# A change to a kernel

A Trainium2 kernel in Tile. Each change is traced through the code before it is run; then its result is given, and at the end why.

## The inputs

From the reference program:

~~~python
D_MODEL = 1024
BATCH = 1
SEQ = 512
DEPTH = 1
N_MEM = 256
RET_HEADS = 4
RET_DV = D_MODEL // 2 // RET_HEADS
RET_DK = RET_DV // 2
RET_QK_W = RET_HEADS * RET_DK
RET_V_W = RET_HEADS * RET_DV
DIFF_HEADS = 4
DIFF_DH = D_MODEL // 2 // DIFF_HEADS // 2
DIFF_DV = 2 * DIFF_DH
DIFF_QK_W = DIFF_HEADS * 2 * DIFF_DH
DIFF_V_W = DIFF_HEADS * DIFF_DV
MIX_W = RET_V_W + DIFF_V_W
IN_COLS = 2 * RET_QK_W + 2 * RET_V_W + 2 * DIFF_QK_W + DIFF_V_W
XATTN_HEADS = 4
XATTN_DH = D_MODEL // XATTN_HEADS
D_FF = ((8 * D_MODEL // 3 + 127) // 128) * 128
RET_CHUNK = 128
Q_BLOCK = 128
ROPE_BASE = 10000.0
EPS = 1e-6
DEPTH_2 = 2
GRID_W = 64
NA_WIN_ROWS = 8
NA_WIN_COLS = 16
NA_HEADS = 16
NA_HEAD_DIM = D_MODEL // NA_HEADS
MLA_HEADS = 16
MLA_Q_RANK = 384
MLA_KV_RANK = 256
MLA_NOPE = 64
MLA_ROPE = 32
MLA_V = 64
PLE_DIM = 256
N_MIXERS = 2
N_A = (DEPTH_2 + 1) // 2
N_B = DEPTH_2 // 2
_drawn_inputs = setup_inputs
def setup_inputs(seed=0):
    out = dict(first_inputs(seed))
    for name, value in second_inputs(seed + 1).items():
        if name != "x":
            out[name + "_2"] = value
    return out
def setup_inputs(seed=0):
    import zlib
    import numpy as np
    out = dict(_drawn_inputs(seed))
    spreads = {}
    factors = {'ffn1_norm': 5.867,
     'mix_norm': 2.903,
     'ret_out_norm': 8.0,
     'diff_lq1': 8.0,
     'diff_lk1': 8.0,
     'diff_out_norm': 7.01,
     'xattn_norm': 8.0,
     'mem_norm': 8.0,
     'ffn2_norm': 8.0,
     'final_norm': 3.37,
     'norm_g_2': 4.945,
     'na_rpb_2': 8.0,
     'mla_q_norm_2': 8.0,
     'mla_kv_norm_2': 8.0,
     'ple_norm_2': 15.398,
     'diff_lk2': 6.276}
    for name, (base, spread) in spreads.items():
        noise = np.random.default_rng([zlib.crc32(name.encode()), seed]).standard_normal(out[name].shape)
        drawn = base * np.exp(spread * noise) if base else spread * noise
        out[name] = __import__('jax').numpy.asarray(drawn.astype(out[name].dtype))
    for name, factor in factors.items():
        out[name] = (out[name] * factor).astype(out[name].dtype)
    return out
~~~

## The kernel

This version passes the check below. Parts that the changes do not touch are left out, as marked.

~~~python
import heapq
import math
from contextlib import ExitStack, contextmanager
import numpy as np
import concourse.bass as bass
import concourse.tile as tile
from concourse import mybir
F32 = mybir.dt.float32
F32R = mybir.dt.float32r
AF = mybir.ActivationFunctionType
OP = mybir.AluOpType
AX = mybir.AxisListType
PSUM = bass.MemoryType.PSUM
P = 128
S = 512
D = 1024
KT = D // P
# ... lines 18 to 26 left out
GAINS = ("ffn1_norm", "mix_norm", "xattn_norm", "mem_norm", "ffn2_norm", "final_norm",
# ... lines 28 to 30 left out
class Pr:
    def __init__(self, done=False):
        self.done = done
# ... lines 34 to 42 left out
class Rows:
    def __init__(self, rbtag=None, psum=False):
        self.rs = self.rb = None
# ... lines 46 to 48 left out
class Norm(Rows):
    def __init__(self, b, gain, which):
        super().__init__()
        self.slack = SLACK[gain]
# ... lines 53 to 126 left out
class PairNorm(Norm):
# ... lines 128 to 164 left out
    def sums(self, i, room, delays):
        b, nc = self.b, self.b.nc
        one, two = slice(0, 256), slice(256, 512)
        y = self.x[i]
        g0, g1 = [self.g[:, q:q + 1] for q in (i, i + 4)]
        stt = nc.vector.scalar_tensor_tensor
        all_ = slice(0, 256)
        def a21():
            q = b.tmp((P, 256), tag="q")
            nc.scalar.activation(q, y[:, two], AF.Copy, scale=g0)
            return q
        def five():
            q = a21()
            def then():
                d = b.tmp((P, 256), tag="q")
                stt(d, self.x[i + 4][:, two], g1, q, OP.mult, OP.subtract)
                self.part(5, i, d, self.t[i], two, None, 0.3)
            b.ev(0.5, then)
        def six():
            q = [b.tmp((P, 256), tag="q") for _ in range(2)]
            d = self.op[5][i]
            stt(q[0], y[:, one], g0, b32(d.hi), OP.mult, OP.add)
            nc.vector.tensor_tensor(q[0], q[0], b32(d.lo), OP.add)
            self.part(6, i, q[0], room[i][0], all_, -1.0, 0.4)
            stt(q[1], self.x[i + 4][:, one], g1, q[0], OP.mult, OP.subtract)
            self.part(3, i, q[1], room[i][1], all_, -1.0, 0.8)
        def seven():
            q = a21()
            def then():
                d = b.tmp((P, 256), tag="q")
                stt(d, y[:, one], g0, q, OP.mult, OP.subtract)
                self.part(7, i, d, room[i][2], all_, None, 0.3)
            b.ev(0.5, then)
        b.ev(delays[0], lambda: (b.need(self.op[2][i].pr), five()))
        b.ev(delays[1], lambda: (b.need(self.op[5][i].pr), six()))
        b.ev(delays[2], seven)
class Builder:
    PSB = {"mm": 3, "sc": 2, "tp": 2, "av": 1}
    PSF = {"tp": 2, "mm": 2, "pp": 4}
# ... lines 204 to 214 left out
        self.bufs = {}
    def nm(self, s):
        self.uid += 1
        return f"{s}_{self.uid}"
    def now(self):
        return self.clock if self.in_event is None else self.in_event
# ... lines 221 to 225 left out
    def pop(self):
        t, _, fn, pr = heapq.heappop(self.heap)
        old, self.in_event = self.in_event, t if self.in_event is None else max(t, self.in_event)
        fn()
        pr.done = True
        then, pr.then = pr.then, []
        for f in then:
            self.parked -= 1
            f()
        self.in_event = old
    def when(self, pr, fn):
        if pr.done:
# ... lines 238 to 242 left out
    def pe(self, us):
        self.clock += us
        while self.heap and self.heap[0][0] <= self.clock:
            self.pop()
    def need(self, *prs):
        for pr in prs:
            while pr is not None and not pr.done:
                t = self.heap[0][0]
                self.pop()
                if self.in_event is None:
                    self.clock = max(self.clock, t)
    def drain(self):
        while self.heap:
            t = self.heap[0][0]
            self.pop()
            self.clock = max(self.clock, t)
    def fill(self, us):
        end = self.clock + us
        while self.filler is not None and self.clock < end:
# ... lines 262 to 264 left out
    def banks(self, psb):
        with self.tc.tile_pool(name="psp", bufs=1, space=PSUM, reuse_waits="tile") as self.psp:
            self.psb = psb
            if "pp" in psb:
# ... lines 269 to 271 left out
    def tmp(self, shape=(P, 512), dtype=F32, tag="t", bufs=None):
        return self.tp.tile(list(shape), dtype, tag=tag, name=self.nm(tag), bufs=bufs or self.bufs.get(tag, 2))
    def ps(self, tag="mm"):
# ... lines 275 to 281 left out
    def wload(self, i, between=None):
# ... lines 283 to 285 left out
        if chain is not None:
# ... lines 287 to 300 left out
        for c in self.halved(i, n):
            self.nc.sync.dma_start(raw[:, c], src[:, c])
            if between is not None:
# ... lines 304 to 320 left out
    def wsplit(self, i):
# ... lines 322 to 326 left out
        if chain is not None:
# ... lines 328 to 338 left out
        bufs = 1 if more else self.WSPLIT
        hi = pool.tile([P, 1024], F32R, tag="whi" + more, name=self.nm("whi"), bufs=bufs)
        lo = pool.tile([P, 1024], F32R, tag="wlo" + more, name=self.nm("wlo"), bufs=bufs)
        for c in self.halved(i, n):
            self.nc.scalar.activation(hi[:, c], raw[:, c], AF.Copy)
            def low(c=c):
                self.nc.vector.tensor_tensor(lo[:, c], raw[:, c], b32(hi[:, c]), OP.subtract)
                if chain is not None and chain[2] is not None:
# ... lines 347 to 350 left out
    def wget(self, pieces, chain=None):
# ... lines 352 to 354 left out
        if self.plan is None:
# ... lines 356 to 374 left out
    def mm3(self, out, lh, ll, rh, rl, start, stop, on=False):
# ... lines 376 to 389 left out
    def rstd_chain(self, acc, nt, d, out, pr, slack, more=None):
        nc = self.nc
        st = {}
        def a():
            st["ps"] = ps = self.ps("tp")
            if more is None:
# ... lines 396 to 404 left out
        def b():
            st["v"] = v = self.sm.tile([P, 4], F32, tag="rv", name=self.nm("rv"), bufs=2)
            s = st["ps"]
            if more is None:
# ... lines 409 to 411 left out
            self.ev(0.25 if more is not None else 0.25 + nt * P / 960, c)
        def c():
            out.rs = rs = self.sm.tile([P, 4], F32, tag="rs", name=self.nm("rs"), bufs=4)
            nc.gpsimd.tensor_tensor(rs[:, :nt], st["v"][:, :nt], self.mhalf[:, :nt], OP.pow)
# ... lines 416 to 419 left out
        def e():
            st["pb"] = pb = self.ps("tp")
            for i in range(nt):
                nc.tensor.transpose(pb[:, i * P:(i + 1) * P], out.rs[:, i:i + 1].to_broadcast([P, P]), self.ident)
# ... lines 424 to 436 left out
    def gemm_list(self, items, acts, nk=KT, late=0, first=2, tag="mm"):
        rest = list(items)
        if late:
# ... lines 440 to 442 left out
            pss = [self.ps(tag) for _ in two]
            for w, ps in zip(ws, pss):
# ... lines 445 to 452 left out
            for w, ps, (_, evac) in zip(ws, pss, two):
# ... lines 454 to 466 left out
    def available(self, pr):
        self.blocked = pr
        return pr is None or pr.done
    def proj(self, name, ys, xt, nxt, k0=0, nk=KT, scale=None, early=0, late=1, first=2, tag="mm"):
        nc = self.nc
        def item(m):
            def evac(ps):
                def add():
                    if scale is None:
# ... lines 476 to 478 left out
                    if nxt is not None:
# ... lines 480 to 495 left out
    def proj_early(self, name, ys, xt, early):
        def item(m):
            return lambda ps: self.ev(0.1, lambda: self.nc.vector.tensor_tensor(xt[m], xt[m], ps, OP.add))
        if early:
            yield from self.gate(lambda: all(y.pr.done for y in ys[:KT // 2]))
            yield from self.pairs(name, range(KT - early, KT), ys, 0, KT // 2, item)
    def vproj(self, name, cols, acts, ntok, dst, nk=KT, w=None):
        if w is None:
# ... lines 504 to 523 left out
    def split(self, hi, lo, src, delay=0.1, scale=None, pr=None, n=512):
        nc = self.nc
        pr = pr or Pr()
        def first():
            if scale is None:
# ... lines 529 to 531 left out
            self.ev(0.25 + n / 1200, second, pr)
        def second():
            if scale is None:
# ... lines 535 to 539 left out
    def stacked(self, mp, t, tag, moving, delay, pr):
# ... lines 541 to 546 left out
        def first():
            nc.scalar.activation(x[0][lo, :], t[lo, :], AF.Copy)
            nc.scalar.activation(x[1][hi, :], t[hi, :], AF.Copy)
            self.ev(1.15, second, None if moving else pr)
            if moving:
                self.ev(1.4, twice)
        def second():
# ... lines 554 to 576 left out
    def softmax(self, sp, bias=None, to=None):
# ... lines 578 to 582 left out
        def mx():
            if bias is None:
                nc.vector.tensor_reduce(st[:, 0:1], sp, AX.X, OP.max, negate=True)
            else:
                out["p"] = self.tmp((P, n), tag="p0") if to is None else to
                nc.vector.tensor_tensor_reduce(out["p"], sp, bias, -1.0, -NEG, OP.add, OP.min, st[:, 0:1])
            self.ev(0.25 + n / 960, ex)
        def ex():
            if bias is None:
# ... lines 592 to 606 left out
    def halves(self, t, hh, po, pr):
# ... lines 608 to 610 left out
        def first():
            nc.scalar.activation(t[r, :], po[o, :], AF.Copy)
            self.ev(0.7, second, pr)
        def second():
# ... lines 615 to 622 left out
    def silu(self, z, ps, n, pr):
        nc = self.nc
        def first():
            nc.vector.scalar_tensor_tensor(z, ps, 0.5, n.rb, OP.mult, OP.mult)
            self.ev(0.75, second)
        def second():
# ... lines 629 to 632 left out
    def ffn(self, pre, n, xt, nxt):
        nc, tc = self.nc, self.tc
        with tc.tile_pool(name="ffp", bufs=1) as self.tp:
# ... lines 636 to 638 left out
            plain = n.plain([self.tmp(dtype=F32R, tag="g") for _ in range(4)])
            for i in range(KT // 2):
                n.sums(i, room, (10.0 + 3.0 * i, 21.0 + 3.0 * i, 38.0 + 2.2 * i))
# ... lines 642 to 649 left out
            self.when(n.pr, lambda: nc.vector.tensor_scalar(nrs, n.rs, -1.0, None, OP.mult))
            hs = [Act(None, None, Pr()) for _ in range(FT)]
            add = OP.add
            def product(p, j, out, start=True, on=False, between=None):
# ... lines 654 to 657 left out
                for c in range(0, 4, nk):
# ... lines 659 to 671 left out
                    if between is not None:
# ... lines 673 to 691 left out
            def sums(dst, src):
                for i in range(2):
                    nc.vector.tensor_tensor(dst[i], src[i], dst[i], add)
            def silus(g, i0):
                self.need(n.pr)
                for i in range(2):
                    nc.scalar.activation(g[i], g[i], AF.Silu, scale=n.rs[:, i0 + i:i0 + i + 1])
# ... lines 699 to 703 left out
                for q in qs:
                    pt = self.ps("tp")
                    for i in range(4):
                        nc.tensor.transpose(pt[:, i * P:(i + 1) * P], h[i][:, q * P:(q + 1) * P], self.ident)
                        self.pe(0.11)
                    f = f0 + q
                    a = self.act("y", f % 8)
                    hs[f].hi, hs[f].lo = a.hi, a.lo
                    self.split(a.hi, a.lo, pt, 0.1, pr=hs[f].pr)
            def down(f0, nk):
                self.run(self.proj(pre + "_w_down", hs[f0:f0 + nk], xt, None, f0, nk, 0.5, late=0))
            def two(tag):
                return [self.ps(tag) for _ in range(2)]
            a = two("pp") + two("pp")
            first(a)
            h, done = [], Pr()
            def first_hidden(outs=a):
                self.need(n.pr)
                for i, o in enumerate(outs):
                    t = self.tmp(tag="u")
                    r = n.rs[:, i:i + 1]
                    nc.scalar.activation(t[:, :256], o[:, :256], AF.Silu, scale=r)
                    nc.vector.scalar_tensor_tensor(t[:, 256:], o[:, 256:], r, t[:, :256], OP.mult, OP.mult)
                    h.append(t[:, 256:])
            self.ev(0.0, first_hidden, done)
            before = 0, h, done
            self.nsplit = 0
            for j in range(1, 6):
                if j == 5:
                    self.apart = self.wi + 14
                x1, x5, x2, x3 = [], [], [], []
                done = Pr()
                def back(half):
                    turned((2 * half, 2 * half + 1), *before)
                def one_(between=None):
                    a = two("mm" if j == 1 else "pp")
                    product(1, j, a, between=between)
                    self.ev(0.1, lambda x=x1: copies(x, a, "g"))
                    return a
                def five(between=None):
                    e = two("pp")
                    product(5, j, e, between=between)
# ... lines 746 to 754 stand in the diff
                    e, pr = five()
                    a = one_(back)
                if j == 2:
                    down(0, 6)
                if j == 4:
                    down(6, 8)
                product(3, j, e, False, True)
                ordered.close()
                product(6, j, a, False, True)
                self.ev(0.1, lambda a=a, x=x2: copies(x, a, "u"))
                o = two("pp" if j == 1 else "mm")
                product(2, j, o)
                def half(o=o, e=e, x=x1, u=x2):
                    sums(x, o)
                    sums(u, e)
                    self.ev(0.7, lambda: silus(x, 0))
                    self.ev(1.4, lambda: hidden(u, x, 0))
                self.ev(0.1, half)
                product(7, j, a, False, True)
                def more(a=a, x=x3, u=x5):
                    copies(x, a, "g")
                    sums(u, a)
                self.ev(0.1, more)
                o = two("pp" if j == 1 else "mm")
                product(4, j, o)
                def rest(o=o, x=x3, u=x5, done=done):
                    for i in range(2):
                        nc.vector.tensor_tensor(x[i], o[i], x[i], add)
                    self.ev(0.7, lambda: silus(x, 2))
                    self.ev(1.4, lambda: hidden(u, x, 2), done)
                self.ev(0.1, rest)
                before = 4 * j - 2, Both(x2, x5), done
            self.ahead = (1, 2)
            g = self.proj(pre + "_w_down", hs[14:22], xt, nxt, 14, 8, 0.5, late=4, first=3, tag="pp")
            for _ in range(8):
                next(g)
            turned((0, 1), *before)
            for _ in range(4):
                next(g)
            turned((2, 3), *before)
            self.run(g)
            self.settle(nxt)
    def mix(self, n, xt, nxt):
        nc, tc = self.nc, self.tc
        with tc.tile_pool(name="mixp", bufs=1) as mp:
# ... lines 800 to 841 left out
            def g_v(key, c0):
# ... lines 843 to 845 left out
                def dst(i, ps):
                    self.need(n.pr)
                    prs.append(self.split(vh[:, i, :], vl[:, i, :], ps, 0.1, n.rs[:, i:i + 1], n=256))
# ... lines 849 to 934 left out
            def head_norm(po, done, sl):
                nz = Rows(psum=True)
                pr = Pr()
                def e1():
                    sq = self.tmp()
                    nc.scalar.activation(sq, po, AF.Square)
                    o = self.tmp(tag="o")
                    nc.scalar.activation(o, po, AF.Copy)
                    pr.then.append(lambda: done(o, nz.rb))
                    self.parked += 1
                    self.ev(0.7, lambda: self.rstd_chain(sq, 4, P, nz, pr, sl))
                self.ev(0.1, e1)
            steps = [(h, j) for h in range(4) for j in range(4)]
            A, PO = {}, {}
# ... lines 949 to 972 left out
            def ret_av(h, j):
                hi, lo, pr = A.pop((h, j, "a"))
                vh, vl, prs = R[f"rv{h // 2}"]
                self.need(pr, *prs)
                if j == 0:
                    PO[h] = self.ps("av")
                hc = slice((h % 2) * P, (h % 2) * P + P)
                self.mm3(PO[h][:, j * P:], vh[:, j, hc], vl[:, j, hc], hi, lo, j == 0, j == 3)
                if j == 3:
                    def done(o, hrb):
                        s, prs_ = R.pop(f"g{h}")
# ... lines 984 to 990 left out
                    head_norm(PO.pop(h), done, SLACK["ret"])
# ... lines 992 to 999 left out
            T, PTR = {}, {}
            PT = [[mp.tile([P, 4, 256], F32R, tag=t, name=self.nm("pt"), bufs=2) for t in ("pqh", "pql")]
# ... lines 1002 to 1005 left out
            def dif_s(h, i):
# ... lines 1007 to 1015 left out
                ss, pp = [None, None], [None, None]
                T[h, i] = pp, pr
                for c in range(2):
# ... lines 1019 to 1026 left out
                    def e2(c):
                        p = pp[c] = self.tmp(tag=f"p{c}")
# ... lines 1029 to 1034 left out
                    nc.vector.reciprocal(st[:, 2:3], st[:, 1:2])
                    nc.vector.reciprocal(st[:, 6:7], st[:, 5:6])
                    nc.vector.tensor_scalar(st[:, 7:8], st[:, 6:7], lam[:, 3:4], None, OP.mult)
                    self.ev(0.3, e4)
                def e4():
                    p = pp[1]
                    nc.gpsimd.tensor_tensor(p[:, :nn], p[:, :nn], st[:, 7:8].to_broadcast([P, nn]), OP.mult)
                    self.ev(0.3 + nn * 0.0021, e5, pr)
                def e5():
                    nc.vector.scalar_tensor_tensor(pp[0][:, :nn], pp[0][:, :nn], st[:, 2:3], pp[1][:, :nn],
                                                   OP.mult, OP.add)
            def dif_t(h, i):
                pp, pr = T.pop((h, i))
                self.need(pr)
                half, b = divmod(i, 2)
                if b == 0:
                    PTR[h, half] = []
                ah, al = PT[half]
                prs = PTR[h, half]
                pt = self.ps("tp")
                for j in range(i + 1):
                    nc.tensor.transpose(pt[:, j * P:(j + 1) * P], pp[0][:, j * P:(j + 1) * P], self.ident)
                    self.pe(0.11)
                pv = pt[:, :P * (i + 1)].rearrange("p (j q) -> p j q", q=P)
                c = slice(b * P, (b + 1) * P)
                prs.append(self.split(ah[:, :i + 1, c], al[:, :i + 1, c], pv, 0.1, n=P * (i + 1)))
            def dif_av(h, half):
                ah, al = PT[half]
                prs = PTR.pop((h, half))
                vh, vl, pv = R[f"dv{h // 2}"]
                self.need(*prs, *pv)
                if half == 0:
                    PO[h] = self.ps("av")
                po = PO[h]
                nk = 2 * half + 2
                hc = slice(h % 2 * P, h % 2 * P + P)
                for j in range(nk):
                    self.mm3(po[:, half * 256:half * 256 + 256], vh[:, j, hc], vl[:, j, hc],
                             ah[:, j, :], al[:, j, :], j == 0, j == nk - 1)
                if half == 1:
                    def done(o, hrb):
                        nc.vector.scalar_tensor_tensor(o, o, dg[:, h:h + 1], hrb, OP.mult, OP.mult)
                        if h >= 2:
# ... lines 1078 to 1084 stand in the diff
                    dif_s(*steps[x])
                self.fill(FILL["dif"][0][x // 4])
                if LT <= x < len(steps) + LT:
                    dif_t(*steps[x - LT])
                self.fill(FILL["dif"][1][x // 4])
                if x >= LA and steps[x - LA][1] % 2 == 1:
                    h, i = steps[x - LA]
                    dif_av(h, i // 2)
            self.finish()
    def finish(self):
        for x in self.filler:
            if x == "blocked":
                self.need(self.blocked)
        self.filler = None
    def run(self, gen):
        for x in gen:
            if x == "blocked":
                self.need(self.blocked)
    def xattn(self, n, mn, xt, nxt):
        nc, tc = self.nc, self.tc
        with tc.tile_pool(name="xap", bufs=1) as mp:
            self.tp = mp
            self.bufs = {"t": 3, "p0": 4}
            g = self.gains["mem_norm"]
            mt = mp.tile([P, KT, 2, NM], F32R, name="memr")
            acc = mp.tile([P, NM], F32, name="macc")
            macts = []
            mz = Rows("mrb")
            mpr = Pr()
            mems = [mp.tile([P, MEMK, NM], F32, tag="ptl", name=self.nm("mem"), bufs=2) for _ in range(0, KT, MEMK)]
            for k, m in enumerate(mems):
                nc.gpsimd.dma_start(m, self.dr["memT"][:, k * MEMK:(k + 1) * MEMK, :])
            for k in range(KT):
                mem = mems[k // MEMK][:, k % MEMK, :]
                a = Act(mt[:, k, 0, :], mt[:, k, 1, :], Pr())
                gk = g[:, k:k + 1]
                nc.scalar.activation(a.hi, mem, AF.Copy, scale=gk)
                if k == 0:
                    nc.scalar.activation(acc, mem, AF.Square)
                else:
                    sq = mp.tile([P, NM], F32, tag="msq", name=self.nm("msq"), bufs=2)
                    nc.scalar.activation(sq, mem, AF.Square)
                    nc.vector.tensor_tensor(acc, acc, sq, OP.add)
                nc.vector.scalar_tensor_tensor(a.lo, mem, gk, b32(a.hi), OP.mult, OP.subtract)
                a.pr.done = True
                macts.append(a)
            self.ev(1.0, lambda: self.rstd_chain(acc, 2, D, mz, mpr, SLACK["mem"]))
# ... lines 1132 to 1136 left out
            def g_kv(h):
# ... lines 1138 to 1153 left out
                def dst(i, ps):
                    pr = Pr()
                    prs.append(pr)
                    self.when(mpr, lambda: self.split(vh[:, i, :], vl[:, i, :], ps, 0.0, mz.rs[:, i:i + 1], pr=pr,
# ... lines 1158 to 1195 left out
            T, PT = {}, {}
# ... lines 1197 to 1207 left out
            def t_(h, i):
                out, pr = T.pop((h, i))
# ... lines 1210 to 1215 left out
                    PT["ps"] = self.ps("tp")
# ... lines 1217 to 1225 left out
            def av(h):
                hi, lo, prs = PT.pop(h)
# ... lines 1228 to 1248 left out
    def pproj(self, i, pp, raw, prr):
        nc = self.nc
        nc.gpsimd.dma_start(raw, self.dr["pT"][i])
        pacts = []
        for k in range(2):
            a = Act(prr[k][:, 0, :], prr[k][:, 1, :])
            a.pr = self.split(a.hi, a.lo, raw[:, k, :], 0.0)
            pacts.append(a)
        def g():
            for q in range(2):
                w = self.wget([x for m in range(4) for x in self.wcol(f"ple_w_proj{i}", 4 * q + m, 0, 2)])
                for m in range(4):
                    ps = self.ps()
                    yield from self.gemm(ps, w, m * 256, pacts, 2)
                    self.ev(0.1, lambda j=4 * q + m, ps=ps: nc.scalar.activation(pp[j], ps, AF.Copy, scale=0.5))
        return g()
    def final1(self, n, xt, x2, pp):
        nc, tc = self.nc, self.tc
        with tc.tile_pool(name="fnp", bufs=1) as mp:
            self.tp = mp
            self.bufs = {"frb": 1}
            gen = self.pproj(0, pp, mp.tile([P, 2, 512], F32, name="ppT"),
# ... lines 1271 to 1283 left out
    def ple_item(self, i, m, n, xt, pp, added):
        nc = self.nc
        def evac(ps, c=slice(0, 512)):
# ... lines 1287 to 1294 left out
            def e3():
                nc.vector.scalar_tensor_tensor(t[:, c], t[:, c], 1.0, pp[m][:, c], OP.add, OP.mult)
# ... lines 1297 to 1300 left out
    def ple(self, n, xt, pp, nxt):
        with self.tc.tile_pool(name="plep", bufs=1) as self.tp:
            self.bufs = {"t": 4}
            self.run(self.gemm_list([self.ple_item(0, m, n, xt, pp, lambda m, c, us: nxt.add(xt[m], m, us))
                                     for m in range(KT)], n.acts, late=LATE["ple"]))
            self.settle(nxt)
    def ple_final(self, n, xt, pp, mp):
# ... lines 1308 to 1310 left out
        halves = (slice(0, 256), slice(256, 512))
        o = {c.start: [mp.tile([P, 4, 256], F32, tag=t, name=self.nm("out"), bufs=2) for t in ("pth", "ptl")]
             for c in halves}
        last, summed = {c.start: Pr() for c in halves}, {c.start: Pr() for c in halves}
        sq7 = {}
        def added(m, c, us):
            cs = [h for h in halves if h.start >= c.start and h.stop <= c.stop]
# ... lines 1318 to 1323 left out
                    if m == KT - 1:
                        sq7[c.start] = t
                        self.ev(0.4, lambda: None, last[c.start])
                    else:
                        self.ev(0.4, lambda: add(t))
                for h in cs:
                    nc.scalar.activation(o[h.start][m // 4][:, m % 4, :], xt[m][:, h], AF.Copy, scale=g[:, m:m + 1])
            def add(t):
                (nc.vector if m >= KT - 2 else nc.gpsimd).tensor_tensor(acc[:, c], acc[:, c], t[:, c], OP.add)
                if m == KT - 2:
                    self.ev(0.4, lambda: None, summed[c.start])
            self.ev(us, sq)
        def sums(c):
            ps = self.ps("tp")
            v, rs = [self.sm.tile([P, 4], F32, tag=t, name=self.nm(t), bufs=n) for t, n in (("rv", 2), ("rs", 4))]
            self.need(summed[c.start])
            for i in range(2):
                nc.tensor.matmul(ps[:, i:i + 1], acc[:, c][:, i * P:i * P + P], self.ones, start=True, stop=True)
            self.need(last[c.start])
            for i in range(2):
                nc.tensor.matmul(ps[:, 2 + i:3 + i], sq7[c.start][:, c][:, i * P:i * P + P], self.ones,
                                 start=True, stop=True)
            self.pe(0.7)
            nc.vector.tensor_scalar(v[:, 2:4], ps[:, 0:2], 1.0 / D, EPS, OP.mult, OP.add)
            nc.vector.scalar_tensor_tensor(v[:, 0:2], ps[:, 2:4], 1.0 / D, v[:, 2:4], OP.mult, OP.add)
            nc.gpsimd.tensor_tensor(rs[:, :2], v[:, 0:2], self.mhalf[:, :2], OP.pow)
            return rs
        def turned(c, rs, tags, engines):
            for q, (tag, e) in enumerate(zip(tags, engines)):
                h, i = q // 2, q % 2
                ps = self.ps(tag)
                for k in range(4):
                    nc.tensor.transpose(ps[:, k * P:k * P + P], o[c.start][h][:, k, i * P:i * P + P], self.ident)
                t = self.ap.tile([P, 512], F32, tag=f"xh{q + c.start // 64}", name=self.nm("tok"), bufs=1)
                if e is nc.scalar:
                    nc.scalar.activation(t, ps, AF.Copy, scale=rs[:, i:i + 1])
                else:
                    nc.vector.tensor_scalar(t, ps, rs[:, i:i + 1], None, OP.mult)
                tok = c.start + i * P
                nc.sync.dma_start(self.dr["out"][tok:tok + P, h * 512:h * 512 + 512], t)
        items = [self.ple_item(1, m, n, xt, pp, added) for m in range(KT)]
        self.run(self.gemm_list(items[:KT - 2], n.acts, late=LATE["ple"]))
# ... lines 1366 to 1379 stand in the diff
    def settle(self, n):
        while n.k < KT:
            self.pop()
    def na(self, n, xt, nxt):
        nc, tc = self.nc, self.tc
        with tc.tile_pool(name="nap", bufs=1) as mp:
            self.tp = mp
            self.bufs = {"t": 2, "p0": 3, "z": 2, "o": 1}
            pm = [mp.tile([P, 384], F32, name=f"pm{i}") for i in range(2)]
            PT = [[mp.tile([P, 3, 256], F32R, name=f"pt{c}{half}") for c in range(2)] for half in range(2)]
            self.zeroed([t for z in [self.act("y", k) for k in (6, 7)] for t in (z.hi, z.lo)])
            for t in pm:
                nc.vector.memset(t, 0.0)
            for half, (j, c) in enumerate(((2, 0), (0, P))):
                for t in PT[half]:
                    nc.scalar.activation(t[:, j, c:c + P], pm[half][:, 0:P], AF.Copy)
            acts = n.acts
            ys = [Act(None, None, Pr()) for _ in range(KT)]
            V, QK, Z, BT = {}, {}, {}, {}
            def g_v(g):
                v = [mp.tile([P, 512], F32R, tag=f"v{i}", name=self.nm("v"), bufs=2) for i in range(4)]
                v = [t.rearrange("p (h d) -> p h d", d=P) for t in v]
                prs = []
                def dst(i, ps):
                    self.need(n.pr)
                    a = ps.rearrange("p (h d) -> p h d", d=64)
                    prs.append(self.split(v[i][:, :, 0:64], v[i][:, :, 64:128], a, 0.1, n.rs[:, i:i + 1], n=256))
                c0 = 2 * D + g * 256
                yield from self.vproj("na_w_in", range(c0, c0 + 256), acts, 4, dst)
                V[g] = v, prs
            def g_qk(p, late=0):
                out = {}
                pr = [Pr(), Pr()]
                def item(c, tag, pr, scale):
                    def evac(ps):
                        def e1():
                            t = self.tmp()
                            nc.vector.scalar_tensor_tensor(t, ps, scale, n.rb, OP.mult, OP.mult)
                            out[tag] = self.stacked(mp, t, tag, tag == "mv", 0.75, pr)
                        self.when(n.pr, e1)
                    return self.wcol("na_w_in", c), evac
                yield from self.gemm_list([item(8 + p, "mv", pr[1], 1.0), item(p, "st", pr[0], 0.125)], acts, late=late)
# ... lines 1422 to 1450 left out
            T, PTR, PO, O = {}, {}, {}, {}
# ... lines 1452 to 1470 left out
            def t_(p, hh, i):
                out, pr = T.pop((p, hh, i))
# ... lines 1473 to 1487 left out
            def av(p, hh, half):
                prs = PTR.pop((p, hh, half))
# ... lines 1490 to 1492 left out
                if half == 0:
                    PO[p, hh] = self.ps("av")
                po = PO[p, hh]
                for j in range(3):
                    for c, pp in enumerate(PT[half]):
                        nc.tensor.matmul(po[:, half * 256:half * 256 + 256], vv[j + half], pp[:, j, :],
                                         start=j == 0 and c == 0, stop=j == 2 and c == 1)
                        self.pe(0.107)
                if half == 1:
# ... lines 1502 to 1504 left out
                    self.halves(o, hh, PO.pop((p, hh)), prs[hh])
                    if hh == 1:
                        require(Z, p)
                        z, prz = Z.pop(p)
# ... lines 1509 to 1526 left out
    def mla(self, n, xt, nxt):
        nc, tc = self.nc, self.tc
        with tc.tile_pool(name="mlp", bufs=1) as mp:
# ... lines 1530 to 1551 left out
            pp = []
# ... lines 1553 to 1566 left out
            def g_lat(which, c0, nt, g, room, late=0):
# ... lines 1568 to 1573 left out
                def item(m):
                    def evac(ps):
# ... lines 1576 to 1578 left out
                        def e2():
                            nonlocal acc
                            if m == 0:
                                acc = self.nrm.tile([P, 512], F32, tag="acc", name=self.nm("lacc"), bufs=1)
                                nc.scalar.activation(acc, room[m], AF.Square)
                                prs[m].done = True
# ... lines 1585 to 1588 left out
                        def e3(sq):
                            nc.vector.tensor_tensor(acc, acc, sq, OP.add)
                            prs[m].done = True
                            if m == nt - 1:
                                self.ev(0.75, lambda: self.rstd_chain(acc, 4, nt * P, nz, pr, SLACK["lat"]))
                                self.ev(2.8 + sum(SLACK["lat"]), e4)
# ... lines 1595 to 1645 left out
                vcols = [128 * (4 * g4 + hd) + 64 + e for hd in range(4) for e in range(64)]
                prs = []
                def dst(i, ps):
                    a = ps.rearrange("p (h d) -> p h d", d=64)
                    prs.append(self.split(v[i][:, :, 0:64], v[i][:, :, 64:128], a, 0.1, n=256))
                yield from self.vproj("mla_w_kvb", vcols, ckv, 4, dst, 2)
                V[g4] = v, prs
            def g_qk(p):
                qcols = [96 * (2 * p + hd) + e for hd in range(2) for e in range(64)]
                kcols = [128 * (2 * p + hd) + e for hd in range(2) for e in range(64)]
                w = self.wget([("mla_w_qb", k * P, qcols) for k in range(3)]
                              + [("mla_w_kvb", k * P, kcols) for k in range(2)])
                pq = self.ps()
                yield from self.gemm(pq, w, 0, cq, 3)
                qt = mp.tile([P, 2, 512], F32R, tag="qt", name=self.nm("qt"), bufs=1)
                pr1 = self.split(qt[:, 0, :], qt[:, 1, :], pq, 0.1, sc)
                pk = self.ps()
                yield from self.gemm(pk, w, 384, ckv, 2)
                kt = mp.tile([P, 2, 512], F32R, tag="kt", name=self.nm("kt"), bufs=1)
                pr2 = self.split(kt[:, 0, :], kt[:, 1, :], pk, 0.1)
                QK[p] = qt, kt, pr1, pr2
            def g_z(p):
                def evac(ps):
                    pr = Pr()
                    if p in (2, 3):
                        z = self.ap.tile([P, 512], F32, tag=free[4 + p], name=self.nm("z"), bufs=1)
                    else:
                        z = self.tmp(tag="z")
                    Z[p] = z, pr
                    self.silu(z, ps, n, pr)
                return self.gemm_list([(self.wcol("mla_w_in", range(672 + p * P, 672 + p * P + P)), evac)], acts)
            def prep():
                two = mp.tile([P, 4, 256], F32, tag="ptl", name=self.nm("room"), bufs=2)
                two = two.rearrange("p (a b) t -> p a (b t)", b=2)
                yield from g_lat(0, 0, 3, qg, [self.tmp(tag="p0") for _ in range(3)], late=LATE["mla0"])
                yield from g_lat(1, 3, 2, kg, [two[:, 0, :], two[:, 1, :]])
                yield from g_kpe()
                yield from g_z(0)
                yield from g_z(1)
                yield from g_qp(0)
                yield from g_qk(0)
                yield from g_v(0)
                yield from g_z(2)
# ... lines 1689 to 1699 stand in the diff
                    if p == 2:
                        yield from g_v(2)
# ... lines 1702 to 1710 stand in the diff
                yield from second
                yield from self.proj_early("mla_w_out", ys, xt, EARLY["mla"])
                yield from self.proj("mla_w_out", ys, xt, nxt, early=EARLY["mla"], late=LATE["mla"])
            def require(d, h):
                while h not in d:
                    if next(self.filler) == "blocked":
                        self.need(self.blocked)
            self.filler = prep()
            steps = [(p, hh, i) for p in range(8) for hh in range(2) for i in range(4)]
            T, PT, PO, O, QS = {}, {}, {}, {}, {}
            at = {"s": -1, "av": -1, "v3": False}
            def place(p, hh):
                if p > 7:
                    return
                require(QP, p // 2)
                require(QK, p)
                qt, kt, pr1, pr2 = QK[p]
                self.need(QP[p // 2][1], pr1, pr2, kpr)
                qp = QP[p // 2][0]
                j = (p % 2) * 2 + hh
                r = slice(64 * hh, 64 * hh + 64)
                qs = QS[p, hh] = mp.tile([96, 2, 512], F32R, tag="qs", name=self.nm("qs"), bufs=2)
                self.move(KS[hh][0:64, :, :], kt[r, :, :])
                self.move(qs[0:64, :, :], qt[r, :, :])
                self.move(qs[64:96, :, :], qp[32 * j:32 * j + 32, :, :])
            def s(p, hh, i):
                at["s"] = p
                qs, ks = QS[p, hh], KS[hh]
                sp = self.ps("sc")
                t = slice(i * P, (i + 1) * P)
                self.mm3(sp, qs[:, 0, t], qs[:, 1, t], ks[:, 0, :], ks[:, 1, :], True, True)
                T[p, hh, i] = self.softmax(sp)
                if i == 3:
                    if hh == 1:
                        at["s"] = p + 1
                    place(p + 1, hh)
            def t_(p, hh, i):
                out, pr = T.pop((p, hh, i))
                self.need(pr)
                half, b = divmod(i, 2)
                if b == 0:
                    PT[p, hh, half] = (mp.tile([P, 4, 256], F32R, tag="pth", name=self.nm("pth"), bufs=2),
                                       mp.tile([P, 4, 256], F32R, tag="ptl", name=self.nm("ptl"), bufs=2), [])
# ... lines 1754 to 1761 left out
            def av(p, hh, half):
# ... lines 1763 to 1766 left out
                hi, lo, prs = PT.pop((p, hh, half))
# ... lines 1768 to 1771 left out
                if half == 0:
                    PO[p, hh] = self.ps("av")
                po = PO[p, hh]
                for j in range(4):
                    for f, pp in enumerate((hi, lo)):
                        nc.tensor.matmul(po[:, half * 256:half * 256 + 256], vv[j], pp[:, j, :],
                                         start=j == 0 and f == 0, stop=j == 3 and f == 1)
                        self.pe(0.107)
                if half == 1:
# ... lines 1781 to 1783 left out
                    self.halves(o, hh, PO.pop((p, hh)), prs[hh])
                    if hh == 1:
                        require(Z, p)
                        z, prz = Z.pop(p)
# ... lines 1788 to 1814 left out
            self.ple_final(nxt, xt, pp, mp)
    def move(self, dst, src):
        self.nc.sync.dma_start(b32(dst), b32(src))
    def build(self):
        nc, tc, dr = self.nc, self.tc, self.dr
        with tc.tile_pool(name="cst", bufs=1) as cst, \
# ... lines 1821 to 1824 left out
            banks.enter_context(self.banks(self.PSF))
            def change(psb):
                banks.close()
                banks.enter_context(self.banks(psb))
# ... lines 1829 to 1838 left out
            ps = self.ps("pp")
            for _ in range(WARM):
                nc.tensor.matmul(ps[:, :256], t[:, :P], t[:, :256], start=True, stop=True)
            with ExitStack() as right:
                with tc.tile_pool(name="res", bufs=1) as res:
# ... lines 1844 to 1865 left out
                    nf = Norm(self, "final_norm", None)
                    nf.rbtag = "frb"
                    n4 = NormOfNorm(self, nf, "na_norm", "final_norm")
                    self.ffn("ffn2", n3, xt, nf)
                    change(self.PSB)
                    res2 = right.enter_context(tc.tile_pool(name="res2", bufs=1, side="right"))
# ... lines 1872 to 1874 left out
                    pp = [ppool.tile([P, 512], F32, name=f"pp{k}") for k in range(KT)]
                    self.final1(nf, xt, x2, pp)
# ... lines 1877 to 1879 left out
                self.ple(n5, x2, pp, n6)
                ppp.__exit__(None, None, None)
                self.mla(n6, x2, Norm(self, "ple1", "y"))
FILL = {
    "ret": ((1.87, 1.29, 3.74, 3.16, 2.38),
        (1.3, 0.13, 0.65, 0.0, 0)),
    "dif": ((3.9, 3.63, 3.0, 3.0, 3.45),
        (0, 1.61, 0.0, 0, 0.1)),
    "xat": ((4.27, 4.58, 1.3, 0, 2.47),
        (0.69, 0.0, 1.17, 0.39, 0)),
    "xav": ((1.02, 2.07, 0.5, 2.05, 1.3),
        (2.6, 0.0, 1.34, 0.65, 0)),
    "na": ((1.3, 2.7, 2.3, 1.3, 2.8, 2.93, 1.59, 0.96, 1.3),
        (0, 1.81, 0.43, 1.65, 0.75, 0.09, 0, 0, 0)),
    "mla": ((0.34, 0.42, 1.36, 0.8, 0.09, 0.26, 0.32, 1.2, 0.98),
        (0, 0.0, 0.0, 0, 0.0, 0, 0, 0, 0.42)),
}
WARM = 5
MLA0 = 6.0
MEMK = 4
EARLY = {
    "mix": 6,
    "xat": 5,
    "na": 5,
    "mla": 0,
}
LATE = {
    "ffn1": 3,
    "ffn2": 1,
    "mix0": 1,
    "mix": 1,
    "xat": 3,
    "na0": 2,
    "na": 1,
    "ple": 1,
    "mla0": 1,
    "mla": 1,
}
LAG = {
    "ret": (0, 2),
    "dif": (2, 3),
    "xat": (2, 3),
    "na": (2, 4),
    "mla": (2, 4),
}
SLACK = {
    "ffn1_norm": (8.9, 1.2),
# ... lines 1927 to 1939 stand in the diff
def tables():
    t = {}
    t["ident"] = np.eye(P, dtype=np.float32)
    pos = np.arange(S, dtype=np.float64)
    inv = 1.0 / (10000.0 ** (np.arange(0, 64, 2, dtype=np.float64) / 64))
    ang = (inv.astype(np.float32)[:, None] * pos.astype(np.float32)[None, :]).astype(np.float64)
    c, s = np.cos(ang), np.sin(ang)
    t["rcs"] = np.stack([np.concatenate([c, c, c, c]), np.concatenate([-s, s, -s, s])], 1).astype(np.float32)
    inv = 1.0 / (10000.0 ** (np.arange(0, 32, 2, dtype=np.float64) / 32))
    tp = (np.arange(S) % 8) * 64 + np.arange(S) // 8
    ang = (inv.astype(np.float32)[:, None] * tp.astype(np.float32)[None, :]).astype(np.float64)
    c, s = np.cos(ang), np.sin(ang)
    t["mcs"] = np.stack([np.concatenate([c] * 8), np.concatenate([-s, s] * 4)], 1).astype(np.float32)
    for n in (32, 16):
        pm = np.zeros((P, P), np.float32)
        for m in range(P):
            pm[m ^ n, m] = 1.0
        t[f"perm{n}"] = pm
    gam = 1.0 - 2.0 ** (-5.0 - np.arange(4, dtype=np.float64))
    rel = np.arange(512)[None, :] - np.arange(P)[:, None]
    dec = np.where(rel[:, None, :] >= 0, gam[None, :, None] ** np.maximum(rel, 0)[:, None, :], 0.0) * 0.125
    t["dec"] = dec.astype(np.float32)
    j = np.arange(512)[None, :] - 384
    t["cmask"] = np.where(j <= np.arange(P)[:, None], 0.0, NEG).astype(np.float32)
    return {k: np.ascontiguousarray(v) for k, v in t.items()}
def na_bias(rpb):
    out = np.full((NAH, P, NA_W), NEG, np.float32)
    for b, (k0, k1, off) in enumerate(NA_SPANS):
        if b == 2:
            continue
        for q in range(P):
            c, r = b * 16 + q // 8, q % 8
            w0 = min(max(c - 8, 0), 48)
            for w in range(w0, w0 + 16):
                a = off + w * 8 - k0
                out[:, q, a:a + 8] = rpb[:, 7 - r:15 - r, w - c + 15]
    return out
SHAPES = {"xT": (D, S), "memT": (P, KT, NM), "pT": (2, P, 2, S), "gains": (P, len(GAINS), KT), "ident": (P, P),
          "rcs": (P, 2, S), "mcs": (P, 2, S), "perm32": (P, P), "perm16": (P, P), "dec": (P, 4, S),
          "cmask": (P, S), "rgain": (P, 4), "dgain": (P, 4), "lq": (P, 4, 64), "nabias": (NAH, P, NA_W),
          "qg": (P, 3), "kg": (P, 2)}
class _Stop(Exception):
    pass
def build_program(stop_after=None):
    import concourse.bacc as bacc
    def emit(plan):
# ... lines 1986 to 1990 left out
        if plan is None:
# ... lines 1992 to 1998 left out
        with tile.TileContext(nc) as tc:
            b.tc = tc
            with tc.manual_schedule(engines={mybir.EngineType.PE, mybir.EngineType.SP, mybir.EngineType.Pool}):
# ... lines 2002 to 2007 left out
def pack(inputs, specs):
    I = {k: np.asarray(v) for k, v in inputs.items()}
# ... lines 2010 to 2036 left out
    g = {"ffn1_norm": I["ffn1_norm"][0], "mix_norm": I["mix_norm"][0], "xattn_norm": I["xattn_norm"][0],
         "mem_norm": I["mem_norm"][0], "ffn2_norm": I["ffn2_norm"][0], "final_norm": I["final_norm"],
# ... lines 2039 to 2058 left out
~~~

## The check

Each version is built for the chip and then run in the instruction-level simulator with its race detector on. The run must end, and the outputs must be finite and agree with the reference within bounds. A version can fail by a data race, a semaphore race, a deadlock, NaN or inf, wrong values, a read of memory that it has not written, or a refusal by the build. The simulator fills memory that was never written with NaN and refuses most reads of bytes that still belong to an earlier tile. Tile gives a tile its slot at its first write; tiles of one tag take their slots in the order in which the code first writes them, while other ready work may be reordered; a deadlock over slots is found when the kernel is built. The race detector takes semaphore waits and drains, with what follows from them, as order. Queue order serves between TensorE's matmuls and transposes, except in the row-tile case below; on another engine it does not order a compute instruction's write after an earlier compute instruction's read, whatever the distance. It also counts as data races, when nothing orders them, two engines on one PSUM bank and 32-partition quadrant, reads included; two matmuls from different row tiles of one tiling mode into one bank and quadrant; and two Pool instructions in which different Q7 cores both read or both write the same 16 partitions, the cores being counted from each operand's start partition. A wait on an engine's compute instruction covers its earlier compute instructions. Most reads of SBUF or PSUM bytes last written under another tensor's name are refused, padding included.

## Change 1, to the kernel above

~~~diff
--- before.py
+++ after.py
@@ -746,9 +746,9 @@
                     return e, self.ev(0.1, lambda x=x5: copies(x, e, "u"))
                 ordered = ExitStack()
                 if j == 1:
-                    ordered.enter_context(tc.manual_schedule(engines={mybir.EngineType.Activation, mybir.EngineType.DVE}))
                     a = one_()
                     e, pr = five()
+                    ordered.enter_context(tc.manual_schedule(engines={mybir.EngineType.Activation}))
                     turned((0, 1), *before)
                     self.need(pr)
                 else:
@@ -1078,7 +1078,7 @@
                             a = self.act("y", 4 + h)
                             ys[4 + h].hi, ys[4 + h].lo = a.hi, a.lo
                         self.split(ys[4 + h].hi, ys[4 + h].lo, o, 0.75, pr=ys[4 + h].pr)
-                    head_norm(PO.pop(h), done, SLACK["dif"])
+                    head_norm(PO.pop(h), done, SLACK["dif" if h < 3 else "dif_end"])
             LT, LA = LAG["dif"]
             for x in range(len(steps) + LA):
                 if x < len(steps):
@@ -1366,14 +1366,16 @@
         ws = [self.wget(p) for p, _ in items[KT - 2:]]
         pss = [self.ps() for _ in ws]
         with self.tc.manual_schedule(engines={mybir.EngineType.Activation, mybir.EngineType.DVE}):
+            rs = None
             for c in halves:
                 for w, ps, (_, evac) in zip(ws, pss, items[KT - 2:]):
                     for k in range(KT):
+                        if c.start and ps is pss[-1] and k == 5:
+                            rs = sums(halves[0])
                         a, wc = n.acts[k], slice(k * P, k * P + P)
                         self.mm3(ps[:, c], w.hi[:, wc], w.lo[:, wc], a.hi[:, c], a.lo[:, c], k == 0, k == KT - 1)
                     evac(ps, c)
             tags = "sc", "sc", "av", "mm"
-            rs = sums(halves[0])
             self.drain()
             turned(halves[0], rs, tags, (nc.vector,) + (nc.scalar,) * 3)
             turned(halves[1], sums(halves[1]), tags, (nc.vector, nc.scalar) * 2)
@@ -1689,11 +1691,15 @@
                 yield from self.gate(lambda: at["s"] >= 0)
                 yield from g_qk(1)
                 yield from g_v(1)
+                def again(tag, dtype):
+                    return mp.tile([P, 2, 512], dtype, tag=tag, name=self.nm("again"), bufs=1)
                 for p in range(1, 7):
                     yield from self.gate(lambda: at["s"] >= p)
                     if p % 2 == 1:
                         yield from g_qp(p // 2 + 1)
                     yield from g_qk(p + 1)
+                    if p == 6:
+                        second = self.pproj(1, pp, again("lat00", F32), [again(x, F32R) for x in ("lat01", "lat02")])
                     if p == 1:
                         yield from g_z(3)
                     yield from self.gate(lambda: at["av"] >= p - 1)
@@ -1702,9 +1708,6 @@
                         yield from g_z(4)
                     if p >= 4:
                         yield from g_z(p + 1)
-                def again(tag, dtype):
-                    return mp.tile([P, 2, 512], dtype, tag=tag, name=self.nm("again"), bufs=1)
-                second = self.pproj(1, pp, again("lat00", F32), [again(x, F32R) for x in ("lat01", "lat02")])
                 yield from self.gate(lambda: at["v3"])
                 pp.extend([t[:, c, :] for t in [again(x, F32) for x in ("lat10", "lat11", "qp", "kt")]
                            for c in range(2)])
@@ -1927,13 +1930,14 @@
     "mix_norm": (2.34, 0.88),
     "xattn_norm": (7.39, 2.43),
     "ffn2_norm": (4.0, 1.5),
-    "final_norm": (1.21, 2.0),
+    "final_norm": (3.0, 2.0),
     "na_norm": (1.0, 2.0),
     "ple0": (4.0, 1.5),
     "mla_norm": (3.04, 1.47),
     "ple1": (6.27, 3.13),
     "ret": (0.76, 1.58),
-    "dif": (0.48, 0.94),
+    "dif": (0.48, 2.4),
+    "dif_end": (0.48, 0.94),
     "lat": (2.46, 2.84),
     "mem": (1, 1.2),
 }
~~~

### Trace

1. Hunks in order.
 - ffn, `j == 1`: DVE leaves the manual schedule, and the Activation one is entered after `one_()` and `five()`. Touches tags `g`, `u`, `mm`, `pp`, `tp`.
 - mix: `SLACK["dif" if h < 3 else "dif_end"]`.
 - `ple_final`: `sums(halves[0])` moves into the last projection group, at `k == 5`. Touches `tp`, `rv`, `rs`, `acc`, `sq7`.
 - mla: `again` is defined before the loop, and `second = self.pproj(1, ...)` runs at `p == 6`. Touches tags `lat00`, `lat01`, `lat02`.
 - SLACK: `final_norm` goes 1.21 to 3.0, `dif` goes (0.48, 0.94) to (0.48, 2.4), and `dif_end` is new with (0.48, 0.94).

2. ffn schedule. Can a freer order close a cycle? PE, SP and Pool stay in code order through the outer `manual_schedule(engines={PE, SP, Pool})`. The old scope fixed ACT and DVE from `one_()` to `ordered.close()`. The new one fixes only ACT, over the tail of that range, so ordering edges are removed and none added. Tiles of one tag keep their first-write order in either form. The emitted instructions are the same: `one_()`, then `five()`, `turned((0, 1), *before)`, `self.need(pr)`. `pr` is bound by `e, pr = five()` before that need. `ordered` exists before the branch, and `ordered.close()` on an empty stack in the other trips does nothing. A set of edges that had no cycle cannot gain one by losing members.

3. Are data dependencies lost with the scope? `turned` transposes `h`, written by `first_hidden` on ACT and DVE. `copies` reads `a` and `e`. These are tile accesses and receive semaphores regardless of scheduling mode. Two engines on one PSUM bank of a tensor are also serialized by Tile. Nothing in the hunk relied on queue order alone.

4. mix lookup. `h` runs 0 to 3, so heads 0, 1, 2 use `dif` and head 3 uses `dif_end`. Both keys are in the new table, and each value has two numbers, as `head_norm` passes whole to `rstd_chain`. `sl` is the only consumer, so only event times move.

5. Does the longer second slack hang the `tp` slots? `Rows(psum=True)` suggests that `done` reads `hrb` straight from the `tp` tile `pb`. `tp` has two slots. Suppose `dif_t` emits two `pt` tiles before `done` is emitted: the second may wait for `pb`'s reader. That reader is `scalar_tensor_tensor(o, o, dg[:, h:h + 1], hrb, ...)` on DVE, which needs `o` and `pb`, both produced by work emitted before. DVE is not under the manual schedule there, so it need not follow a later split. Its output goes back into `o`, already allocated. No edge leads from it to the later transposes, so no cycle.

6. `final_norm` at 3.0. Larger first slack puts more PE work before the row-broadcast transposes. Could `mm` tiles pile up whose evacuation waits on the norm? The bodies of `ps`, `gemm_list` and `when` that deal with parked evacuations are left out, so this cannot be traced to the end. Other norms use 7.39 and 6.27 through the same functions, and the values are only event offsets. No printed line shows a cycle at 3.0.

7. `ple_final`, names and trips. Halves start at 0 and 256. First half: `c.start` is 0, so the new condition is false for both `ps`. Second half, first `ps`: `ps is pss[-1]` is false. Second half, second `ps`: at `k == 5` it fires once. `rs` is therefore not None when `turned(halves[0], rs, ...)` reads it.

8. Do the needs end? `summed[0]` is fired by `add` of item 6, and `last[0]` by `sq` of item 7, both for the first half. Both `evac(ps, c)` calls for that half came before the second half began, so their events are in the heap or already popped. `need` pops in time order, so earlier items' adds into `acc` are emitted first. `sq7[0]` is set in the same event that schedules `last[0]`.

9. PE now waits inside an open group: could that close a loop? The sum matmuls need `acc` and `sq7[0]`, from ACT/DVE/Pool work on first-half PSUM data, complete by PE order before. Events of item 6's second half may be popped in between; their matmuls also precede. Item 7's second-half evacuation is emitted only after `k == 7`, so the ordered ACT and DVE queues hold nothing that waits on the interrupted group ahead of the needed squares.

10. Does the interruption damage accumulation? `sums` writes a `tp` tile; the open group is in an `mm` tile, and live PSUM tiles do not share a bank. The Trainium skill's PSUM page says a first matmul clears bits of its own 2 KiB bank only. The open group's bits thus stay set, and `k == 5` adds. Within the `tp` tile each of four columns is one start-and-stop matmul, so a later clear loses nothing.

11. Slots there: `tp` takes two, one per `sums`; `rv` has 2 and `rs` has 4, used twice. `turned` needs `sc` twice, `av` and `mm`; `mm` has three, two held by `pss`. `sq7[0]`'s tile is read by PE earlier than before, so its slot is released sooner.

12. mla: `pproj` is no generator. It issues `dma_start(raw, ...)` and the splits at once; only `g()` is lazy. So `lat00` to `lat02` are overwritten from `p == 6` on. Who still reads them? `g_lat(0, 0, 3, ...)` makes three `cq` tiles, and `cq` is used by `g_qk` (`self.gemm(pq, w, 0, cq, 3)`) and, by its role, by `g_qp`. `g_qp` runs 1 at p=1, 2 at p=3, 3 at p=5. `g_qk(p + 1)` is 7 at p=6 and is fully emitted by the `yield from` just above. What remains is `g_z(7)` on `acts`, `g_v` on `ckv`, `second` on `pacts` and the `mla_w_out` projection on `ys`; none of them reads `cq`.

13. Do writes precede reads under the new names? The DMA fills all of `raw` [128, 2, 512], and each split writes both planes of `prr[k]`. `a.pr` guards the matmuls. The DMA waits on `cq`'s release, which PE reaches by emitted work alone. ACT's split may wait for the DMA, a delay only.

14. `pp` is still empty at the call, but `g()` reads `pp[j]` only in `yield from second`, after `pp.extend`. `range(1, 7)` reaches 6, so `second` is bound. Weight requests sit in `g()`, so their order stands.

15. Weighing: the riskiest new access is the early overwrite of the `cq` slots, closed by `yield from g_qk(p + 1)` ending just before it as the last reader. The residual risk is slot deadlock from changed event times in unprinted code. Forecast: the version should pass.

Verdict before the run: it passes the check (chance of passing: 83 in 100).

### Result

The version passed the check.

## Why change 1 passed

A near version deadlocked:

~~~text
DeadlockException: Deadlock detected!
Tile again_2992_15049 (needed by I-15052, InstDMACopy from kernel.py::1251) is waiting for a slot of tag 'lat00' of pool 'mlp' (bufs=1); all of that tag's slots are held by lat_2543_13103.
If the tiles on a line above must be live at the same time, raise bufs= for their tag or give some of them another tag.
  line 2057, in kernel: nc, b = build_program()
  line 2008, in build_program: return emit(emit(None)[1].asked)
  line 2003, in emit: with tile.TileContext(nc) as tc:
~~~

From that version to this one:

~~~diff
--- before.py
+++ after.py
@@ -1698,7 +1698,7 @@
                     if p % 2 == 1:
                         yield from g_qp(p // 2 + 1)
-                    if p == 5:
+                    yield from g_qk(p + 1)
+                    if p == 6:
                         second = self.pproj(1, pp, again("lat00", F32), [again(x, F32R) for x in ("lat01", "lat02")])
-                    yield from g_qk(p + 1)
                     if p == 1:
                         yield from g_z(3)
~~~

The riskiest edit is the early `second = self.pproj(1, pp, again("lat00", F32), ...)`. `pproj` is not a generator: its call reaches `nc.gpsimd.dma_start(raw, self.dr["pT"][i])` at once, and only `g()` waits for `yield from second`. Tag `lat00` has `bufs=1`, so that DMA needs the old `lat` tile released, which requires all its readers to be done.

The printed readers run through `cq`, as in `self.gemm(pq, w, 0, cq, 3)`. At `p == 6`, `yield from g_qk(p + 1)` emits `g_qk(7)`, the last of them, before `second` is built. `g_qp(3)` came at `p == 5`. Afterwards `g_z(7)` uses `acts`, and `g_v` uses `ckv`.

The near version called `pproj` at `p == 5`, ahead of `g_qk(6)` and `g_qk(7)`. The message names I-15052, an `InstDMACopy`, waiting for `lat00`, held by `lat_2543_13103`. The slot's release then depended on readers written after the DMA. Pool keeps code order under `manual_schedule`, so those readers likely depended on work queued behind the DMA; the message does not print the rest of the cycle. The deciding rule, one slot held until its tile's accessors finish, comes from the message and the code's `bufs=1`. The near version failed in the build, so nothing reached a chip.

The trace in hindsight. The forecast was right. Step 12 decided it: it saw that `pproj` issues its DMA when called and that `g_qk(7)` precedes it. Recounted, `g_qp` runs 1, 2, 3 at p = 1, 3, 5, and `g_qk(p + 1)` is 7 at p = 6. Two steps are inexact, and neither bears on the verdict. Step 3 has `h` written on ACT and DVE, but ACT writes `t[:, :256]` and only DVE writes the `t[:, 256:]` that `h` holds. Step 12 has the splits issued at once, but `split` leaves both halves to later events, the second through `self.ev(0.25 + n / 1200, second, pr)`. Step 12 took `g_qp` as a `cq` reader "by its role", its body being left out, and step 13's split order rests on partly left-out lines. Step 2's "cannot gain one by losing members" is a guess about the builder, since another order may change slot waits. Step 6 left the 3.0 slack open; the pass settles that, and the freer ffn order, for this build in the simulator only.

To carry over. When a tile that reuses a single-slot tag is created earlier, list every later-emitted reader of the old tile, and check whether the call that writes the new one acts at once or only when its generator is run.
